# A change to a kernel

A Trainium2 kernel in Tile. Each change is traced through the code before it is run; then its result is given, and at the end why.

## The inputs

From the reference program:

~~~python
D_MODEL = 1024
BATCH = 1
SEQ = 512
DEPTH = 2
GRID_W = 64
CTX_LEN = 256
N_MIXERS = 2
EXPAND = 2
E_WIDTH = EXPAND * D_MODEL
HEAD_K = 128
N_HEADS = E_WIDTH // HEAD_K
HEAD_V = E_WIDTH // N_HEADS
CHUNK = 16
CONV_W = 31
EPS = 1e-6
kernel_name = "hgrn2_conformer_hybrid_dit"
_first_inputs = setup_inputs
_narrow_inputs = setup_inputs
_drawn_inputs = setup_inputs
def setup_inputs(seed: int = 0) -> dict:
    key = jax.random.key(seed)
    ks = jax.random.split(key, 20)
    n_a = (DEPTH + 1) // 2
    n_b = DEPTH // 2
    f32 = jnp.float32
    def w(k, shape, fan_in):
        return jax.random.normal(k, shape, f32) * fan_in ** -0.5
    def small(k, shape, s=0.02):
        return jax.random.normal(k, shape, f32) * s
    return {
        "x": jax.random.normal(ks[0], (BATCH, SEQ, D_MODEL), f32),
        "c": jax.random.normal(ks[1], (BATCH, D_MODEL), f32),
        "ctx": jax.random.normal(ks[2], (BATCH, CTX_LEN, D_MODEL), f32),
        "c_ctx": jax.random.normal(ks[3], (D_MODEL,), f32),
        "norm_g": 1.0 + small(ks[4], (DEPTH, D_MODEL)),
        "ada_w": w(ks[5], (DEPTH, D_MODEL, 3 * D_MODEL), D_MODEL),
        "ada_b": small(ks[6], (DEPTH, 3 * D_MODEL)),
        "hgrn_w_in": w(ks[7], (n_a, D_MODEL, 5 * E_WIDTH), D_MODEL),
        "hgrn_lb_logits": small(ks[8], (2, n_a, E_WIDTH), 0.1),
        "hgrn_norm_g": 1.0 + small(ks[9], (n_a, HEAD_V)),
        "hgrn_w_out": w(ks[10], (n_a, E_WIDTH, D_MODEL), E_WIDTH),
        "conv_w_in": w(ks[11], (n_b, D_MODEL, 3 * E_WIDTH), D_MODEL),
        "conv_b_in": small(ks[12], (n_b, 3 * E_WIDTH)),
        "conv_dw": w(ks[13], (n_b, CONV_W, E_WIDTH), CONV_W),
        "conv_dw_b": small(ks[14], (n_b, E_WIDTH)),
        "conv_ln_g": 1.0 + small(ks[15], (n_b, E_WIDTH)),
        "conv_ln_b": small(ks[16], (n_b, E_WIDTH)),
        "conv_w_out": w(ks[17], (n_b, E_WIDTH, D_MODEL), E_WIDTH),
        "conv_b_out": small(ks[18], (n_b, D_MODEL)),
        "final_norm_g": 1.0 + small(ks[19], (D_MODEL,)),
    }
def setup_inputs(seed=0):
    import zlib
    import numpy as np
    out = dict(_first_inputs(seed))
    spreads = {}
    factors = {}
    for name, (base, spread) in spreads.items():
        noise = np.random.default_rng([zlib.crc32(name.encode()), seed]).standard_normal(out[name].shape)
        drawn = base * np.exp(spread * noise) if base else spread * noise
        out[name] = __import__('jax').numpy.asarray(drawn.astype(out[name].dtype))
    for name, factor in factors.items():
        out[name] = (out[name] * factor).astype(out[name].dtype)
    return out
def setup_inputs(seed=0):
    out = dict(_narrow_inputs(seed))
    wider = {'ctx': 8.81,
     'c_ctx': 9.73,
     'norm_g': 5.02,
     'hgrn_norm_g': 6.29,
     'conv_b_in': 10.69,
     'conv_dw_b': 8.26,
     'conv_ln_g': 9.41,
     'conv_ln_b': 11.87,
     'conv_b_out': 6.23,
     'final_norm_g': 3.16}
    for name, times in wider.items():
        mean = out[name].mean()
        out[name] = (mean + times * (out[name] - mean)).astype(out[name].dtype)
    return out
def setup_inputs(seed=0):
    import zlib
    import numpy as np
    out = dict(_drawn_inputs(seed))
    spreads = {}
    factors = {}
    for name, (base, spread) in spreads.items():
        noise = np.random.default_rng([zlib.crc32(name.encode()), seed]).standard_normal(out[name].shape)
        drawn = base * np.exp(spread * noise) if base else spread * noise
        out[name] = __import__('jax').numpy.asarray(drawn.astype(out[name].dtype))
    for name, factor in factors.items():
        out[name] = (out[name] * factor).astype(out[name].dtype)
    return out
~~~

## The kernel

This version passes the check below. Parts that the changes do not touch are left out, as marked.

~~~python
from contextlib import ExitStack
import numpy as np
import concourse.bass as bass
import concourse.tile as tile
from concourse import mybir
from concourse._compat import with_exitstack
F32 = mybir.dt.float32
F32R = mybir.dt.float32r
U8 = mybir.dt.uint8
AF = mybir.ActivationFunctionType
ALU = mybir.AluOpType
PSUM = bass.MemoryType.PSUM
P = 128
D = 1024
KD = D // P
L = 512
LC = 256
LT = L + LC
E2 = 2048
NH = 16
NB = L // P
CH = 16
NCH = L // CH
EPS = 1e-6
GRID = 64
ROWS = L // GRID
TAPS = 31
NDFT = 79
NR = 1 + 3 * ((NDFT - 1) // 2)
EMAX = 2.0 ** 60
ZMIN = -41.0
ADA_F32 = 3
C_RESET = 0
C_PRE = C_RESET + L
C_SUF = C_PRE + 256
C_IDN = C_SUF + 256
C_MASK = C_IDN + P
C_FWD = C_MASK + 5 * P
C_INV = C_FWD + P
C_TAP = C_INV + GRID
C_END = C_TAP + P
def cut(ap, offset, dims):
    return bass.AP(tensor=ap.tensor, offset=ap.offset + offset, ap=[ap.ap[0]] + [list(d) for d in dims])
@with_exitstack
def hybrid_kernel(ctx: ExitStack, tc: tile.TileContext, xT, ctxT, cvec, consts, norm_g, ada_b, ada_a, ada_c,
                  lb_logits, w_in, w_v, hnorm_g, w_out, c_in, c_bab, c_gate, c_dw, c_cols, c_out, c_outb, out):
    nc = tc.nc
    mm = nc.tensor.matmul
    act = nc.scalar.activation
    V = nc.vector
    G = nc.gpsimd
    nc.scalar.add_instruction(mybir.InstLoadActFuncSet(name=f"I-{nc.next_id()}", act_func_set_id=6, ins=[], outs=[], engine=mybir.EngineType.Activation))
    cpool = ctx.enter_context(tc.tile_pool(name="cpool", bufs=1))
    wpool = ctx.enter_context(tc.tile_pool(name="wpool", bufs=3))
    l0 = ExitStack()
    ps_p = l0.enter_context(tc.tile_pool(name="ps_p", bufs=3, space=PSUM))
    ps_s = l0.enter_context(tc.tile_pool(name="ps_s", bufs=2, space=PSUM))
    ps_o = l0.enter_context(tc.tile_pool(name="ps_o", bufs=1, space=PSUM))
    ps_m = l0.enter_context(tc.tile_pool(name="ps_m", bufs=2, space=PSUM))
    p0 = l0.enter_context(tc.tile_pool(name="p0", bufs=1))
    x_sb = cpool.tile([P, KD, L], F32, name="x_sb")
    h_hi = cpool.tile([P, KD, L], F32R, name="h_hi")
    h_lo = cpool.tile([P, KD, L], F32R, name="h_lo")
    cv = cpool.tile([P, KD, 2], F32, name="cv")
# ... lines 65 to 67 left out
    kc = p0.tile([P, C_MASK], F32, name="kc")
# ... lines 69 to 73 left out
    ng = cpool.tile([P, 2, KD], F32, name="ng")
    nc.gpsimd.dma_start(out=ng, in_=norm_g)
    ab = cpool.tile([P, 2, 24], F32, name="ab")
    nc.gpsimd.dma_start(out=ab, in_=ada_b)
    hng = cpool.tile([P, 1], F32, name="hng")
    lbl = cpool.tile([P, 2, NH], F32, name="lbl")
    ccols = cpool.tile([P, 5, NH], F32, name="ccols")
    outb = cpool.tile([P, 2, KD], F32, name="outb")
    ones = cpool.tile([P, P], F32, name="ones")
    V.memset(ones, 1.0)
    eps = cpool.tile([P, 1], F32, name="eps")
    V.memset(eps, EPS)
    zeros = cpool.tile([1, P], F32R, name="zeros")
    V.memset(zeros.bitcast(F32), 0.0)
    V.tensor_copy(out=zeros, in_=zeros.bitcast(F32))
    def sigmoid_of_exp(t, pool_min=True):
        (G if pool_min else V).tensor_scalar(out=t, in0=t, scalar1=EMAX, scalar2=None, op0=ALU.min)
        act(out=t, in_=t, func=AF.Ln, bias=1.0)
        act(out=t, in_=t, func=AF.Exp, scale=-1.0)
    sc = cpool.tile([P, KD, 2], F32, name="sc")
    act(out=sc, in_=cv, func=AF.Exp, scale=-1.0)
    sigmoid_of_exp(sc, False)
    V.tensor_tensor(out=sc, in0=sc, in1=cv, op=ALU.mult)
    sc4 = cpool.tile([P, KD, 4], F32R, name="sc4")
    V.tensor_copy(out=sc4[:, :, 0:2], in_=sc)
    V.tensor_tensor(out=sc4[:, :, 2:4], in0=sc, in1=sc4[:, :, 0:2].bitcast(F32), op=ALU.subtract)
    mod_s = cpool.tile([P, KD, 2], F32, name="mod_s")
    mod_g = cpool.tile([P, KD, 2], F32, name="mod_g")
    ab1 = cpool.tile([P, KD], F32, name="ab1")
    V.tensor_scalar(out=ab1, in0=ab[:, 0, KD:2 * KD], scalar1=1.0, scalar2=None, op0=ALU.add)
    def split(pool, raw, shape, name, lo_eng, tags, bufs):
        hi = pool.tile([P] + shape, F32R, name=f"{name}_hi", tag=tags[0], bufs=bufs)
        act(out=hi, in_=raw, func=AF.Copy)
        lo = pool.tile([P] + shape, F32R, name=f"{name}_lo", tag=tags[1], bufs=bufs)
        lo_eng.tensor_tensor(out=lo, in0=raw, in1=hi.bitcast(F32), op=ALU.subtract)
        return hi, lo
    def ada_start(jj, pool, sel):
        ps = ps_m.tile([P, 512], F32, name=f"adaps{jj}", tag="ms")
        for kk in range(4):
            raw = pool.tile([P, 2, 512], F32, name=f"ada{jj}_{kk}", tag="araw", bufs=6)
            nc.sync.dma_start(out=raw, in_=ada_a[jj, kk])
            if jj < ADA_F32:
                for k in range(2):
                    mm(ps[0:2], lhsT=sc[:, 2 * kk + k, :], rhs=raw[:, k, :], start=(kk == 0 and k == 0), stop=(kk == 3 and k == 1))
                continue
            hi, lo = split(pool, raw, [2, 512], f"ada{jj}_{kk}", V if kk % 2 else G, ("ahi", "alo"), 3)
            for k in range(2):
                mm(ps[0:4], lhsT=sc4[:, 2 * kk + k, :], rhs=hi[:, k, :], start=(kk == 0 and k == 0), stop=False)
            for k in range(2):
                mm(ps[0:2], lhsT=sc4[:, 2 * kk + k, 0:2], rhs=lo[:, k, :], start=False, stop=(kk == 3 and k == 1))
        n = 2 if jj < ADA_F32 else 4
        row = pool.tile([4, 512], F32, name=f"adarow{jj}", tag="adarow", bufs=2)
        V.tensor_copy(out=row[0:n], in_=ps[0:n])
        pt_ = ps_m.tile([P, 512], F32, name=f"adat{jj}", tag="ms")
# ... lines 128 to 134 left out
    adac = cpool.tile([P, 32], F32, name="adac")
    def ada_piece(src, col, psp=ps_m):
        raw = wpool.tile([P, KD, P], F32, name=f"adb{col}", tag="raw")
        nc.sync.dma_start(out=raw, in_=src)
        acc = wpool.tile([P, P], F32, name=f"adacc{col}", tag="adacc", bufs=2)
        V.tensor_scalar(out=acc, in0=raw[:, 0, :], scalar1=sc[:, 0, 0:1], scalar2=None, op0=ALU.mult)
        for k in range(1, KD):
            V.scalar_tensor_tensor(out=acc, in0=raw[:, k, :], scalar=sc[:, k, 0:1], in1=acc, op0=ALU.mult, op1=ALU.add)
        ps = psp.tile([P, 512], F32, name=f"adbps{col}", tag="ms")
        mm(ps[:, 0:1], lhsT=acc, rhs=ones[:, 0:1], start=True, stop=True)
        lay, c0 = (0, 16 + col) if col < 8 else (1, col - 8)
        V.tensor_tensor(out=adac[:, col:col + 1], in0=ps[:, 0:1], in1=ab[:, lay, c0:c0 + 1], op=ALU.add)
    def rms_rstd(src, T, pool, psp, name):
        acc = pool.tile([P, T], F32, name=f"{name}_acc", tag=f"acc{T}", bufs=1)
        for k in range(KD):
# ... lines 150 to 152 left out
            sq = pool.tile([P, T], F32, name=f"{name}_sq{k}", tag=f"sq{T}", bufs=2)
            act(out=sq, in_=src[k], func=AF.Square)
            V.tensor_tensor(out=acc, in0=acc, in1=sq, op=ALU.add)
        ps = psp.tile([P, 512], F32, name=f"{name}_ss", tag="ms")
        mm(ps[:, :T], lhsT=ones, rhs=acc, start=True, stop=True)
        act(out=acc, in_=ps[:, :T], func=AF.Ln, scale=1.0 / D, bias=eps)
        act(out=acc, in_=acc, func=AF.Exp, scale=-0.5)
        return acc
    def modulate(t, k, gcol, scol, hi, lo):
        act(out=hi[:, k, :], in_=t, func=AF.Identity, scale=gcol, bias=scol)
        V.tensor_scalar(out=t, in0=t, scalar1=gcol, scalar2=scol, op0=ALU.mult, op1=ALU.add)
        V.tensor_tensor(out=lo[:, k, :], in0=t, in1=hi[:, k, :].bitcast(F32), op=ALU.subtract)
    def wpiece(src, shape, name, lo_eng):
        raw = wpool.tile([P] + shape, F32, name=f"{name}_raw", tag="raw")
        nc.sync.dma_start(out=raw, in_=src)
        return split(wpool, raw, shape, name, lo_eng, ("whi", "wlo"), 3)
    with l0:
        hc_hi = p0.tile([P, KD, LC], F32R, name="hc_hi")
        hc_lo = p0.tile([P, KD, LC], F32R, name="hc_lo")
        masks = p0.tile([P, 5, P], U8, name="masks")
        a1s = [p0.tile([P, L], F32, name=f"a1_{i}") for i in range(2)]
        a2s = [p0.tile([P, L], F32, name=f"a2_{i}") for i in range(1)]
        for t in a1s + a2s:
            V.memset(t, 0.0)
        with tc.tile_pool(name="pinit", bufs=1) as pi:
            mk = pi.tile([P, 5, P], F32, name="mk")
            nc.gpsimd.dma_start(out=mk, in_=consts[:, C_MASK:C_FWD].rearrange("p (a b) -> p a b", a=5))
            V.tensor_copy(out=masks, in_=mk)
            sel = pi.tile([4, 2], F32, name="sel")
            V.tensor_tensor(out=sel, in0=ident[0:4, 0:2], in1=ident[0:4, 2:4], op=ALU.add)
            rs = rms_rstd([x_sb[:, k, :] for k in range(KD)], L, pi, ps_m, "rx")
            wfirst, early, done = {}, [], {}
            for jj in range(4):
                ada_start(jj, pi, sel)
                if jj == 0:
                    c_sb = pi.tile([P, KD, LC], F32, name="c_sb")
                    for i in range(2):
                        nc.sync.dma_start(out=c_sb[:, 4 * i:4 * i + 4, :], in_=ctxT[:, 4 * i:4 * i + 4, :])
                    rc = rms_rstd([c_sb[:, k, :] for k in range(KD)], LC, pi, ps_m, "rc")
                else:
                    raw = pi.tile([P, KD, P], F32, name=f"wz0_{jj}_raw", tag="araw", bufs=6)
                    nc.sync.dma_start(out=raw, in_=w_in[2 + (jj - 1) % 2, 0, (jj - 1) // 2])
                    wfirst[jj - 1] = split(wpool, raw, [KD, P], f"wz0_{jj}", V, ("whi", "wlo"), 3)
                    early.append(ps_p.tile([P, 512], F32, name=f"pzs{jj}", tag="pj"))
                for k in (2 * jj, 2 * jj + 1):
                    t = pi.tile([P, L], F32, name=f"xn{k}", tag="nn", bufs=KD)
                    V.tensor_tensor(out=t, in0=x_sb[:, k, :], in1=rs, op=ALU.mult)
                    modulate(t, k, mod_g[:, k, 0:1], mod_s[:, k, 0:1], h_hi, h_lo)
                    G.tensor_tensor(out=c_sb[:, k, :], in0=c_sb[:, k, :], in1=rc, op=ALU.mult)
                    modulate(c_sb[:, k, :], k, mod_g[:, k, 1:2], mod_s[:, k, 1:2], hc_hi, hc_lo)
                for i, ps in enumerate(early):
                    hi, lo = wfirst[i]
                    for k in range(done.get(i, 0), 2 * jj + 2):
                        mm(ps, lhsT=hi[:, k, :], rhs=h_hi[:, k, :], start=(k == 0), stop=False)
                        mm(ps, lhsT=hi[:, k, :], rhs=h_lo[:, k, :], start=False, stop=False)
                        mm(ps, lhsT=lo[:, k, :], rhs=h_hi[:, k, :], start=False, stop=(k == KD - 1))
                    done[i] = 2 * jj + 2
            nc.sync.dma_start(out=hng, in_=hnorm_g)
# ... lines 211 to 213 left out
            lb = cpool.tile([P, 2, NH], F32, name="lb")
            lbe = cpool.tile([P, 2, NH], F32, name="lbe")
            V.tensor_tensor(out=lbe, in0=lbl, in1=lbl, op=ALU.subtract)
            act(out=lbe, in_=lbe, func=AF.Exp)
            V.reciprocal(out=lb, in_=lbe)
            V.tensor_tensor(out=lbe, in0=lbe, in1=lb, op=ALU.mult)
            V.tensor_tensor(out=lb, in0=lbe, in1=lbe, op=ALU.subtract)
            lb1 = cpool.tile([P, 2, NH], F32, name="lb1")
            V.tensor_scalar(out=lb1, in0=lb, scalar1=-1.0, scalar2=1.0, op0=ALU.mult, op1=ALU.add)
            lnl = cpool.tile([P, 2, NH], F32, name="lnl")
            V.tensor_scalar(out=lnl, in0=lb1, scalar1=1.0 / EMAX, scalar2=None, op0=ALU.max)
            act(out=lnl, in_=lnl, func=AF.Ln)
        pt = l0.enter_context(tc.tile_pool(name="pt", bufs=1))
        def proj(w, rhi, rlo, T, name):
            hi, lo = w
            ps = ps_p.tile([P, 512], F32, name=name, tag="pj")
            for k in range(KD):
                mm(ps[:, :T], lhsT=hi[:, k, :], rhs=rhi[:, k, :], start=(k == 0), stop=False)
                mm(ps[:, :T], lhsT=hi[:, k, :], rhs=rlo[:, k, :], start=False, stop=False)
            for k in range(KD):
                mm(ps[:, :T], lhsT=lo[:, k, :], rhs=rhi[:, k, :], start=False, stop=(k == KD - 1))
            return ps
        def proj_v(ws, lhi, llo, t, name):
            ps = ps_p.tile([P, 512], F32, name=name, tag="pj")
            c = slice(t * P, (t + 1) * P)
            for k in range(KD):
                hi, lo = ws[k // 4]
                mm(ps[:, :256], lhsT=lhi[:, k, c], rhs=hi[:, k % 4, :], start=(k == 0), stop=False)
                mm(ps[:, :256], lhsT=llo[:, k, c], rhs=hi[:, k % 4, :], start=False, stop=False)
            for k in range(KD):
                hi, lo = ws[k // 4]
                mm(ps[:, :256], lhsT=lhi[:, k, c], rhs=lo[:, k % 4, :], start=False, stop=(k == KD - 1))
            return ps
        def silu_of(ps, t, name):
            e = pt.tile([P, L], F32, name=f"{name}_e", tag="se", bufs=2)
            V.tensor_scalar(out=t, in0=ps, scalar1=ZMIN, scalar2=None, op0=ALU.max)
            act(out=e, in_=t, func=AF.Exp, scale=-1.0)
            act(out=e, in_=e, func=AF.Ln, bias=1.0)
            act(out=e, in_=e, func=AF.Exp, scale=-1.0)
            V.tensor_tensor(out=t, in0=t, in1=e, op=ALU.mult)
        og = {}
        def gla(h, j, sg, qs, v, gs):
            n = f"h{h}"
            sigmoid_of_exp(sg)
            gt = pt.tile([P, 2, LT], F32, name=f"{n}_gt", tag="gt", bufs=1)
            for d in range(2):
                act(out=gt[:, d, :], in_=sg[:, d, :], func=AF.Ln, scale=lb1[:, d, h:h + 1], bias=lb[:, d, h:h + 1])
            V.tensor_tensor_scan(out=gt[:, 0, 0:L], data0=reset, data1=gt[:, 0, 0:L], initial=0.0, op0=ALU.mult, op1=ALU.add)
            V.tensor_tensor_scan(out=gt[:, 1, 0:L][:, ::-1], data0=reset, data1=gt[:, 1, 0:L][:, ::-1], initial=0.0,
                                 op0=ALU.mult, op1=ALU.add)
            ec = pt.tile([P, 2, LC], F32, name=f"{n}_ec", tag="ec", bufs=1)
            G.memset(ec[:, 0, LC - 1:LC], 0.0)
            G.memset(ec[:, 1, 0:1], 0.0)
            cm1 = ones[:, 0:1]
            V.tensor_tensor_scan(out=ec[:, 0, 0:LC - 1][:, ::-1], data0=cm1.broadcast_to([P, LC - 1]),
                                 data1=gt[:, 0, L + 1:LT][:, ::-1], initial=0.0, op0=ALU.mult, op1=ALU.add)
            V.tensor_tensor_scan(out=ec[:, 1, 1:LC], data0=cm1.broadcast_to([P, LC - 1]), data1=gt[:, 1, L:LT - 1], initial=0.0,
                                 op0=ALU.mult, op1=ALU.add)
            for d in range(2):
                act(out=ec[:, d], in_=ec[:, d], func=AF.Exp, bias=lnl[:, d, h:h + 1])
            V.scalar_tensor_tensor(out=ec, in0=sg[:, :, L:LT], scalar=1.0, in1=ec, op0=ALU.subtract, op1=ALU.mult, reverse0=True)
            pst_ = ps_m.tile([P, 4, P], F32, name=f"{n}_ct", tag="ms")
            for d in range(2):
                for t in range(2):
                    mm(pst_[:, 2 * d + t, :], lhsT=ec[:, d, t * P:(t + 1) * P], rhs=ident, start=True, stop=True)
            act(out=ec, in_=cut(pst_, 0, [[LC, 2], [1, LC]]), func=AF.Copy)
            S = pt.tile([P, 2, NB, P], F32, name=f"{n}_S", tag="S", bufs=1)
            cj = slice(j * P, (j + 1) * P)
            for d in range(2):
                p_ = ps_m.tile([P, 512], F32, name=f"{n}_s0{d}", tag="ms")
                for t in range(2):
                    mm(p_[:, :P], lhsT=ec[:, d, t * P:(t + 1) * P], rhs=v[:, NB + t, cj], start=(t == 0), stop=(t == 1))
                act(out=S[:, d, 0 if d == 0 else NB - 1, :], in_=p_[:, :P], func=AF.Copy)
            g0 = gt[:, 0, :]
            tot = pt.tile([P, 258], F32, name=f"{n}_tot", tag="tot", bufs=1)
            G.memset(tot[:, 0:258:257], 0.0)
            ref = pt.tile([P, 2, 2, NCH], F32, name=f"{n}_ref", tag="ref", bufs=1)
            for d in range(2):
                te = cut(g0, d * LT + (CH - 1 if d == 0 else 0), [[0, 4], [CH, NCH]])
                V.tensor_copy(out=cut(tot, 1 + d * 128, [[NCH, 4], [1, NCH]]), in_=te)
            rr = cut(g0, CH // 2, [[LT - 1, 2], [CH, NCH]])
            te2 = cut(tot, 1, [[128, 2], [1, NCH]])
            G.tensor_tensor(out=ref[:, 1], in0=te2, in1=rr, op=ALU.subtract)
            pre = pt.tile([P, 2, 4, NCH], F32, name=f"{n}_pre", tag="pre", bufs=1)
            suf = pt.tile([P, 2, 4, NCH], F32, name=f"{n}_suf", tag="suf", bufs=1)
# ... lines 299 to 303 left out
            fac = pt.tile([P, 2, 2, 4, NCH], F32, name=f"{n}_fac", tag="fac", bufs=1)
            for d in range(2):
                a, b = (pre, suf) if d == 0 else (suf, pre)
                rd = cut(g0, d * (LT - 1) + CH // 2, [[0, 4], [CH, NCH]])
                gd = cut(ref, 64 + d * NCH, [[0, 4], [1, NCH]])
                G.tensor_tensor(out=fac[:, 0, d], in0=a[:, d], in1=rd, op=ALU.add)
                G.tensor_tensor(out=fac[:, 1, d], in0=b[:, d], in1=gd, op=ALU.add)
            act(out=fac, in_=fac, func=AF.Exp)
            dec = pt.tile([P, 2, NB], F32, name=f"{n}_dec", tag="dec", bufs=1)
            for d in range(2):
                o = d * 128 + (7 if d == 0 else 0)
                G.tensor_tensor(out=dec[:, d], in0=cut(fac, o + 3 * NCH, [[8, NB]]), in1=cut(fac, 256 + o, [[8, NB]]), op=ALU.mult)
            f16 = pt.tile([P, NCH], F32, name=f"{n}_f16", tag="f16", bufs=1)
            G.tensor_tensor(out=cut(f16, 0, [[2, 16]]), in0=cut(fac, 256, [[2, 16]]), in1=cut(fac, 1, [[2, 16]]), op=ALU.mult)
            G.tensor_tensor(out=cut(f16, 1, [[2, 16]]), in0=cut(fac, 256 + 128 + 1, [[2, 16]]), in1=cut(fac, 128, [[2, 16]]), op=ALU.mult)
            V.tensor_copy(out=ref[:, 0], in_=rr)
            gx = cut(g0, 0, [[LT, 2], [CH, NCH], [1, CH]])
            V.tensor_tensor(out=gx, in0=gx, in1=cut(ref, 0, [[NCH, 2], [1, NCH], [0, CH]]), op=ALU.subtract)
            df = gt[:, :, 0:L]
            qh = pt.tile([P, 2, L], F32, name=f"{n}_qh", tag="qh", bufs=1)
            kh = pt.tile([P, 2, L], F32, name=f"{n}_kh", tag="kh", bufs=1)
            act(out=qh, in_=df, func=AF.Exp)
            for d in range(2):
                act(out=kh[:, d], in_=df[:, d], func=AF.Exp, scale=-1.0, bias=lnl[:, d, h:h + 1])
            V.tensor_tensor(out=qh, in0=qh, in1=cut(qs, 0, [[0, 2], [1, L]]), op=ALU.mult)
            V.scalar_tensor_tensor(out=kh, in0=sg[:, :, 0:L], scalar=1.0, in1=kh, op0=ALU.subtract, op1=ALU.mult, reverse0=True)
            kb = pt.tile([P, 2, 3 * P], F32, name=f"{n}_kb", tag="kb", bufs=1)
            V.tensor_tensor(out=cut(kb, 0, [[3 * P, 2], [CH, 24], [1, CH]]), in0=cut(kh, 0, [[L + P, 2], [CH, 24], [1, CH]]),
                            in1=cut(fac, 256 + 3 * NCH, [[128 + 8, 2], [1, 24], [0, CH]]), op=ALU.mult)
            for d in range(2):
                p_ = ps_m.tile([P, 512], F32, name=f"{n}_kt{d}", tag="ms")
# ... lines 335 to 337 left out
                p2 = ps_m.tile([P, 512], F32, name=f"{n}_pp{d}", tag="ms")
# ... lines 339 to 341 left out
                for i in range(3):
                    if d == 0:
                        src, dst, pb, db = i, i + 1, i, i
                    else:
                        src, dst, pb, db = 3 - i, 2 - i, 2 - i, 3 - i
                    V.scalar_tensor_tensor(out=S[:, d, dst, :], in0=S[:, d, src, :], scalar=dec[:, d, db:db + 1],
                                           in1=kb[:, d, pb * P:(pb + 1) * P], op0=ALU.mult, op1=ALU.add)
            a1, a2 = a1s[h % 2], a2s[0]
            for lev in (2, 1, 0):
# ... lines 351 to 353 left out
                kl = pt.tile([P, L], F32, name=f"{n}_kl{lev}", tag="lk", bufs=2)
# ... lines 355 to 358 left out
                else:
                    ql = pt.tile([P, L], F32, name=f"{n}_ql{lev}", tag="lq", bufs=2)
# ... lines 361 to 368 left out
                p_ = ps_s.tile([P, 512], F32, name=f"{n}_sc{lev}", tag="sc")
                for b in range(NB):
                    bs = slice(b * P, (b + 1) * P)
                    if lev == 0:
                        qq = cut(qh, L + b * P, [[2 * CH, 4], [CH - L, 2], [1, CH]])
                    else:
                        qq = ql[:, bs]
                    mm(p_[:, bs], lhsT=kl[:, bs], rhs=qq, start=True, stop=True)
                V.copy_predicated(out=cut(a1, 0, [[P, NB], [1, P]]), mask=cut(masks, lev * P, [[0, NB], [1, P]]), data=cut(p_, 0, [[P, NB], [1, P]]))
            for d in range(2):
                p_ = ps_s.tile([P, 512], F32, name=f"{n}_dg{d}", tag="sc")
                for b in range(NB):
                    bs = slice(b * P, (b + 1) * P)
                    mm(p_[:, bs], lhsT=kh[:, d, bs], rhs=qh[:, d, bs], start=True, stop=True)
                if d == 0:
                    V.copy_predicated(out=cut(a1, 0, [[P, NB], [1, P]]), mask=cut(masks, 3 * P, [[0, NB], [1, P]]), data=cut(p_, 0, [[P, NB], [1, P]]))
                else:
                    V.copy_predicated(out=cut(a2, 0, [[P, NB], [1, P]]), mask=cut(masks, 4 * P, [[0, NB], [1, P]]), data=cut(p_, 0, [[P, NB], [1, P]]))
            A = pt.tile([P, L], F32, name=f"{n}_A", tag="lq", bufs=2)
            G.tensor_tensor(out=A, in0=a1, in1=a2, op=ALU.add)
            qv = cut(qh, 0, [[L, 2], [CH, NCH], [1, CH]])
            V.tensor_tensor(out=qv, in0=qv,
                            in1=cut(fac, 3 * NCH, [[128, 2], [1, NCH], [0, CH]]), op=ALU.mult)
            po = ps_o.tile([P, 512], F32, name=f"{n}_o", tag="o")
            mm(po, lhsT=zeros, rhs=h_hi[0:1, 0, :], start=True, stop=False)
            for b in range(NB):
                bs = slice(b * P, (b + 1) * P)
                mm(po[:, bs], lhsT=v[:, b, cj], rhs=A[:, bs], start=False, stop=False)
                for d in range(2):
                    mm(po[:, bs], lhsT=S[:, d, b, :], rhs=qh[:, d, bs], start=False, stop=(b == NB - 1 and d == 1))
            sq = pt.tile([P, L], F32, name=f"{n}_sq", tag="osq", bufs=1)
            act(out=sq, in_=po, func=AF.Square)
            pr = ps_m.tile([P, 512], F32, name=f"{n}_ms", tag="ms")
            mm(pr, lhsT=ones, rhs=sq, start=True, stop=True)
            act(out=sq, in_=pr, func=AF.Ln, scale=1.0 / P, bias=eps)
            act(out=sq, in_=sq, func=AF.Exp, scale=-0.5)
            V.tensor_tensor(out=sq, in0=sq, in1=po, op=ALU.mult)
            V.scalar_tensor_tensor(out=sq, in0=sq, scalar=hng, in1=gs, op0=ALU.mult, op1=ALU.mult)
            hi = pt.tile([P, L], F32R, name=f"{n}_oh", tag="oh", bufs=4)
            lo = pt.tile([P, L], F32R, name=f"{n}_ol", tag="ol", bufs=4)
            act(out=hi, in_=sq, func=AF.Copy)
            V.tensor_tensor(out=lo, in0=sq, in1=hi.bitcast(F32), op=ALU.subtract)
            og[h] = (hi, lo)
        def out_proj(hs):
            n = len(hs)
            for mq in range(4):
                hi, lo = wpiece(w_out[mq, :, hs[0]:hs[0] + n, :], [n, 256], f"wo{hs[0]}_{mq}", V)
                for mi in range(2):
                    m = mq * 2 + mi
                    c = slice(mi * P, (mi + 1) * P)
                    ps = ps_p.tile([P, 512], F32, name=f"op{hs[0]}_{m}", tag="pj")
                    for i, h in enumerate(hs):
                        mm(ps, lhsT=hi[:, i, c], rhs=og[h][0], start=(i == 0), stop=False)
                        mm(ps, lhsT=hi[:, i, c], rhs=og[h][1], start=False, stop=False)
                        mm(ps, lhsT=lo[:, i, c], rhs=og[h][0], start=False, stop=(i == n - 1))
                    V.scalar_tensor_tensor(out=x_sb[:, m, :], in0=ps, scalar=adac[:, m:m + 1], in1=x_sb[:, m, :], op0=ALU.mult,
                                           op1=ALU.add)
        for gi in range(8):
            sgs = [pt.tile([P, 2, LT], F32, name=f"sg{gi}_{j}", tag="sg", bufs=2) for j in range(2)]
            for j in range(2):
                for d in range(2):
                    if gi == 0 and 2 * j + d < 3:
                        w, ps = wfirst[2 * j + d], early[2 * j + d]
                    else:
                        w = wpiece(w_in[2 + d, gi, j], [KD, P], f"wz{gi}_{d}{j}", V)
                        ps = proj(w, h_hi, h_lo, L, f"pz{gi}_{d}{j}")
                    act(out=sgs[j][:, d, 0:L], in_=ps, func=AF.Exp, scale=-1.0)
                    ps = proj(w, hc_hi, hc_lo, LC, f"pc{gi}_{d}{j}")
                    act(out=sgs[j][:, d, L:LT], in_=ps[:, :LC], func=AF.Exp, scale=-1.0)
            qss = []
            for j in range(2):
                w = wpiece(w_in[0, gi, j], [KD, P], f"wq{gi}_{j}", V)
                ps = proj(w, h_hi, h_lo, L, f"pq{gi}_{j}")
                qs = pt.tile([P, L], F32, name=f"qs{gi}_{j}", tag="qs", bufs=2)
                silu_of(ps, qs, f"q{gi}_{j}")
                qss.append(qs)
            ws = [wpiece(w_v[gi, kh], [4, 256], f"wv{gi}_{kh}", V) for kh in range(2)]
            v = pt.tile([P, 6, 256], F32, name=f"v{gi}", tag="v", bufs=2)
            for t in range(6):
                if t < NB:
                    ps = proj_v(ws, h_hi, h_lo, t, f"pv{gi}_{t}")
                else:
                    ps = proj_v(ws, hc_hi, hc_lo, t - NB, f"pv{gi}_{t}")
                act(out=v[:, t, :], in_=ps[:, :256], func=AF.Copy)
            gss = []
            for j in range(2):
                w = wpiece(w_in[4, gi, j], [KD, P], f"wg{gi}_{j}", V)
                ps = proj(w, h_hi, h_lo, L, f"pg{gi}_{j}")
                gs = pt.tile([P, L], F32, name=f"gs{gi}_{j}", tag="gs", bufs=2)
                silu_of(ps, gs, f"g{gi}_{j}")
                gss.append(gs)
            if gi % 2 == 0 and gi:
                out_proj(list(range(2 * gi - 4, 2 * gi)))
            for j in range(2):
                gla(2 * gi + j, j, sgs[j], qss[j], v, gss[j])
            for col in range(*((0, 4, 8, 11, 14, 17, 20, 22, 24)[gi:gi + 2])):
                ada_piece(ada_c[col], col)
        out_proj([12, 13])
        out_proj([14, 15])
    with ExitStack() as l1:
        pa = l1.enter_context(tc.tile_pool(name="pa", bufs=4, space=PSUM))
        pf = l1.enter_context(tc.tile_pool(name="pf", bufs=2, space=PSUM))
        pm = l1.enter_context(tc.tile_pool(name="pm", bufs=2, space=PSUM))
        p1 = l1.enter_context(tc.tile_pool(name="p1", bufs=1))
        m1 = p1.tile([P, KD], F32, name="m1")
        V.tensor_scalar(out=m1, in0=adac[:, 16:24], scalar1=1.0, scalar2=None, op0=ALU.add)
        V.tensor_tensor(out=m1, in0=m1, in1=ng[:, 1, :], op=ALU.mult)
        with tc.tile_pool(name="pmod", bufs=1) as pd:
            xg = []
            for k in range(KD):
                t = pd.tile([P, L], F32, name=f"xg{k}", tag="nn", bufs=KD)
                act(out=t, in_=x_sb[:, k, :], func=AF.Copy, scale=m1[:, k:k + 1])
                xg.append(t)
            rs = rms_rstd([x_sb[:, k, :] for k in range(KD)], L, pd, pm, "r1")
            for k in range(KD):
                V.tensor_tensor(out=xg[k], in0=xg[k], in1=rs, op=ALU.mult)
                act(out=h_hi[:, k, :], in_=xg[k], func=AF.Identity, bias=adac[:, 8 + k:9 + k])
                V.scalar_tensor_tensor(out=h_lo[:, k, :], in0=xg[k], scalar=adac[:, 8 + k:9 + k], in1=h_hi[:, k, :].bitcast(F32),
                                       op0=ALU.add, op1=ALU.subtract)
        fraw = p1.tile([P, P], F32, name="fraw")
        nc.gpsimd.dma_start(out=fraw, in_=consts[:, C_FWD:C_INV])
        f_hi = p1.tile([P, P], F32R, name="f_hi")
        f_lo = p1.tile([P, P], F32R, name="f_lo")
        V.tensor_copy(out=f_hi, in_=fraw)
        V.tensor_tensor(out=f_lo, in0=fraw, in1=f_hi.bitcast(F32), op=ALU.subtract)
        inv = p1.tile([P, GRID], F32, name="inv")
        nc.gpsimd.dma_start(out=inv, in_=consts[:, C_INV:C_TAP])
        tap = p1.tile([P, P], F32, name="tap")
        nc.gpsimd.dma_start(out=tap, in_=consts[:, C_TAP:C_END])
        y = []
        s1 = p1.tile([P, L], F32, name="s1")
        with tc.tile_pool(name="pu", bufs=1) as pu:
            for g in range(4):
                bb = pu.tile([P, 2, 512], F32, name=f"bb{g}", tag="bb", bufs=1)
                nc.gpsimd.dma_start(out=bb, in_=c_bab[:, :, g * 512:(g + 1) * 512].partition_broadcast(P))
                dw = pu.tile([TAPS, 512], F32, name=f"dw{g}", tag="dw", bufs=1)
                nc.gpsimd.dma_start(out=dw, in_=c_dw[:, g * 512:(g + 1) * 512])
                wt = pu.tile([P, 512], F32, name=f"wt{g}", tag="wt", bufs=1)
                ps = pm.tile([P, 512], F32, name=f"wtp{g}", tag="ms")
                mm(ps[:NR], lhsT=tap[:TAPS, :NR], rhs=dw, start=True, stop=True)
                act(out=wt[:NR], in_=ps[:NR], func=AF.Copy)
                sgl = [pu.tile([P, 512], F32, name=f"sgl{g}_{t}", tag="sgl", bufs=4) for t in range(NB)]
                uh = [pu.tile([P, 512], F32R, name=f"uh{g}_{t}", tag="uh", bufs=4) for t in range(NB)]
                ul = [pu.tile([P, 512], F32R, name=f"ul{g}_{t}", tag="ul", bufs=4) for t in range(NB)]
                for part in (1, 0):
                    pss = [pa.tile([P, 512], F32, name=f"pa{part}_{g}_{t}", tag="pa") for t in range(NB)]
                    for kq in range(4):
                        hi, lo = wpiece(c_in[part, g, kq], [2, 512], f"ci{part}_{g}_{kq}", V if kq % 2 else G)
                        for t in range(NB):
                            c = slice(t * P, (t + 1) * P)
                            for k in range(2):
                                mm(pss[t], lhsT=h_hi[:, 2 * kq + k, c], rhs=hi[:, k, :], start=(kq == 0 and k == 0), stop=False)
                                mm(pss[t], lhsT=h_lo[:, 2 * kq + k, c], rhs=hi[:, k, :], start=False, stop=False)
                            for k in range(2):
                                mm(pss[t], lhsT=h_hi[:, 2 * kq + k, c], rhs=lo[:, k, :], start=False, stop=(kq == 3 and k == 1))
                    for t in range(NB):
                        if part == 1:
                            V.tensor_tensor(out=sgl[t], in0=pss[t], in1=bb[:, 1, :], op=ALU.add)
                            act(out=sgl[t], in_=sgl[t], func=AF.Sigmoid)
                        else:
                            ta = pu.tile([P, 512], F32, name=f"ta{g}_{t}", tag="ta", bufs=2)
# ... lines 530 to 533 left out
                pr = [pu.tile([P, 512], F32, name=f"pr{g}_{r}", tag="pr", bufs=8) for r in range(ROWS)]
                for r in range(ROWS):
                    ps = pf.tile([P, 512], F32, name=f"pf{g}_{r}", tag="pf")
# ... lines 537 to 541 left out
                for i in range(4):
                    ct = 4 * g + i
                    ps = pm.tile([P, 512], F32, name=f"pi{ct}", tag="ms")
                    for r in range(ROWS):
                        mm(ps[:, r * GRID:(r + 1) * GRID], lhsT=pr[r][:NR, i * P:(i + 1) * P], rhs=inv[:NR, :], start=True, stop=True)
                    y.append(p1.tile([P, L], F32, name=f"y{ct}", tag="y", bufs=NH))
                    act(out=y[ct], in_=ps, func=AF.Identity, bias=ccols[:, 0, ct:ct + 1])
                    if ct == 0:
                        V.tensor_copy(out=s1, in_=y[0])
                    else:
                        V.tensor_tensor(out=s1, in0=s1, in1=y[ct], op=ALU.add)
                ada_piece(ada_c[24 + 2 * g], 24 + 2 * g, pm)
                ada_piece(ada_c[25 + 2 * g], 25 + 2 * g, pm)
        pg = l1.enter_context(tc.tile_pool(name="pg", bufs=1))
        gb = pg.tile([P, KD], F32, name="gb")
        V.tensor_tensor(out=gb, in0=adac[:, 24:32], in1=outb[:, 0, :], op=ALU.mult)
        for m in range(KD):
            act(out=x_sb[:, m, :], in_=x_sb[:, m, :], func=AF.Identity, bias=gb[:, m:m + 1])
        ps = pm.tile([P, 512], F32, name="mean", tag="ms")
        mm(ps, lhsT=ones, rhs=s1, start=True, stop=True)
        mean = pg.tile([P, L], F32, name="mean_sb")
        act(out=mean, in_=ps, func=AF.Copy, scale=1.0 / E2)
        s2 = [pg.tile([P, L], F32, name=f"s2_{i}") for i in range(2)]
        for ct in range(NH):
# ... lines 566 to 569 left out
            else:
                sq = pg.tile([P, L], F32, name=f"sq{ct}", tag="lsq", bufs=4)
                act(out=sq, in_=y[ct], func=AF.Square)
                eng.tensor_tensor(out=acc, in0=acc, in1=sq, op=ALU.add)
        ps = pm.tile([P, 512], F32, name="var", tag="ms")
        mm(ps, lhsT=ones, rhs=s2[0], start=True, stop=False)
        mm(ps, lhsT=ones, rhs=s2[1], start=False, stop=True)
        rstd = pg.tile([P, L], F32, name="rstd")
        act(out=rstd, in_=ps, func=AF.Ln, scale=1.0 / E2, bias=eps)
        act(out=rstd, in_=rstd, func=AF.Exp, scale=-0.5)
        for ct in range(NH):
            V.tensor_tensor(out=y[ct], in0=y[ct], in1=rstd, op=ALU.mult)
            V.tensor_scalar(out=y[ct], in0=y[ct], scalar1=ccols[:, 2, ct:ct + 1], scalar2=ccols[:, 3, ct:ct + 1],
                            op0=ALU.mult, op1=ALU.add)
            s = pg.tile([P, L], F32, name=f"ys{ct}", tag="lsq", bufs=4)
# ... lines 585 to 587 left out
        for ct in range(NH):
            w = wpiece(c_gate[ct], [KD, P], f"cg{ct}", G)
            ps = pa.tile([P, 512], F32, name=f"pgt{ct}", tag="pa")
            for k in range(KD):
                mm(ps, lhsT=w[0][:, k, :], rhs=h_hi[:, k, :], start=(k == 0), stop=False)
                mm(ps, lhsT=w[0][:, k, :], rhs=h_lo[:, k, :], start=False, stop=False)
            for k in range(KD):
                mm(ps, lhsT=w[1][:, k, :], rhs=h_hi[:, k, :], start=False, stop=(k == KD - 1))
            gate = pg.tile([P, L], F32, name=f"gate{ct}", tag="gate", bufs=NH)
            act(out=gate, in_=ps, func=AF.Sigmoid, bias=ccols[:, 1, ct:ct + 1])
            V.scalar_tensor_tensor(out=gate, in0=ps, scalar=ccols[:, 1, ct:ct + 1], in1=gate, op0=ALU.add, op1=ALU.mult)
            V.tensor_tensor(out=gate, in0=gate, in1=y[ct], op=ALU.mult)
            zhi.append(p1.tile([P, L], F32R, name=f"zhi{ct}", tag="y", bufs=NH))
            act(out=zhi[ct], in_=gate, func=AF.Copy)
            zlo.append(pg.tile([P, L], F32R, name=f"zlo{ct}", tag="zlo", bufs=NH))
            V.tensor_tensor(out=zlo[ct], in0=gate, in1=zhi[ct].bitcast(F32), op=ALU.subtract)
        fs = pg.tile([P, L], F32, name="fs")
        for mq in range(4):
            ps2 = [pa.tile([P, 512], F32, name=f"cop{mq}_{mi}", tag="pa") for mi in range(2)]
            for kq in range(4):
                hi, lo = wpiece(c_out[mq, :, 4 * kq:4 * kq + 4, :], [4, 256], f"co{mq}_{kq}", V if kq % 2 else G)
                for mi in range(2):
                    c = slice(mi * P, (mi + 1) * P)
# ... lines 611 to 617 left out
            for mi in range(2):
# ... lines 619 to 623 left out
                else:
                    sq = pg.tile([P, L], F32, name=f"fsq{m}", tag="lsq", bufs=4)
                    act(out=sq, in_=x_sb[:, m, :], func=AF.Square)
                    if m < KD - 1:
                        V.tensor_tensor(out=fs, in0=fs, in1=sq, op=ALU.add)
                act(out=x_sb[:, m, :], in_=x_sb[:, m, :], func=AF.Copy, scale=outb[:, 1, m:m + 1])
        pss = pf.tile([P, 512], F32, name="fss", tag="pf")
        mm(pss, lhsT=ones, rhs=fs, start=True, stop=False)
        mm(pss, lhsT=ones, rhs=sq, start=False, stop=True)
        act(out=rstd, in_=pss, func=AF.Ln, scale=1.0 / D, bias=eps)
        act(out=rstd, in_=rstd, func=AF.Exp, scale=-0.5)
        for m in range(KD):
            (G if m % 3 == 2 else V).tensor_tensor(out=x_sb[:, m, :], in0=x_sb[:, m, :], in1=rstd, op=ALU.mult)
            nc.sync.dma_start(out=out[:, m, :], in_=x_sb[:, m, :])
def _constants():
# ... lines 639 to 658 left out
    B = np.concatenate([np.ones((1, GRID)), ur + ui, ur, ui])
    A = np.concatenate([np.ones((1, TAPS)), wr, wi - wr, wr + wi])
    cr, ci = 2 * np.cos(au) / n, -2 * np.sin(au) / n
    C = np.concatenate([np.ones((1, GRID)) / n, cr + ci, ci, -cr])
# ... lines 663 to 665 left out
    k[:TAPS, C_TAP:C_TAP + NR] = A.T
    return k
def _layout(x, c, ctx, c_ctx, norm_g, ada_w, ada_b, hgrn_w_in, hgrn_lb_logits, hgrn_norm_g, hgrn_w_out, conv_w_in, conv_b_in,
            conv_dw, conv_dw_b, conv_ln_g, conv_ln_b, conv_w_out, conv_b_out, final_norm_g):
    def cols(a, n):
        return a.reshape(a.shape[:-1] + (n, P))
    d = {}
    d["xT"] = x[0].T.reshape(KD, P, L).transpose(1, 0, 2)
    d["ctxT"] = ctx[0].T.reshape(KD, P, LC).transpose(1, 0, 2)
    d["cvec"] = np.stack([c[0], c_ctx]).reshape(2, KD, P).transpose(2, 1, 0)
    d["consts"] = _constants()
# ... lines 677 to 681 left out
    d["lb_logits"] = hgrn_lb_logits[:, 0].reshape(2, NH, P).transpose(2, 0, 1)
    d["w_in"] = hgrn_w_in[0].reshape(KD, P, 5, 8, 2, P).transpose(2, 3, 4, 1, 0, 5)
    d["w_v"] = hgrn_w_in[0][:, E2:2 * E2].reshape(2, 4, P, 8, 256).transpose(3, 0, 2, 1, 4)
    d["hnorm_g"] = hgrn_norm_g[0].reshape(P, 1)
# ... lines 686 to 693 left out
    d["c_outb"] = np.stack([conv_b_out[0], final_norm_g]).reshape(2, KD, P).transpose(2, 0, 1)
    return {k: np.ascontiguousarray(v) for k, v in d.items()}
def kernel(**inputs):
    import concourse.bacc as _bacc
    from concourse.bass_utils import run_bass_kernel_spmd as _run
    arrays = {f"in_{k}": v for k, v in _layout(**{k: np.asarray(v) for k, v in inputs.items()}).items()}
    nc = _bacc.Bacc("TRN2", target_bir_lowering=False, num_devices=1)
    args = [nc.dram_tensor(k, v.shape, mybir.dt.from_np(v.dtype), kind="ExternalInput").ap() for k, v in arrays.items()]
    args.append(nc.dram_tensor("out_0", (P, KD, L), F32, kind="ExternalOutput").ap())
    with tile.TileContext(nc, schedule_with_timeline_sim=True) as tc:
        hybrid_kernel(tc, *args)
    r = _run(nc, [arrays], core_ids=[0])
    got = np.asarray(r.results[0]["out_0"])
    return np.ascontiguousarray(got.transpose(1, 0, 2).reshape(D, L).T)[None]
~~~

## The check

Each version is built for the chip and then run in the instruction-level simulator with its race detector on. The run must end, and the outputs must be finite and agree with the reference within bounds. A version can fail by a data race, a semaphore race, a deadlock, NaN or inf, wrong values, a read of memory that it has not written, or a refusal by the build. The simulator fills memory that was never written with NaN and refuses most reads of bytes that still belong to an earlier tile. Tile gives a tile its slot at its first write; tiles of one tag take their slots in the order in which the code first writes them, while other ready work may be reordered; a deadlock over slots is found when the kernel is built. The race detector takes semaphore waits and drains, with what follows from them, as order. Queue order serves between TensorE's matmuls and transposes, except in the row-tile case below; on another engine it does not order a compute instruction's write after an earlier compute instruction's read, whatever the distance. It also counts as data races, when nothing orders them, two engines on one PSUM bank and 32-partition quadrant, reads included; two matmuls from different row tiles of one tiling mode into one bank and quadrant; and two Pool instructions in which different Q7 cores both read or both write the same 16 partitions, the cores being counted from each operand's start partition. A wait on an engine's compute instruction covers its earlier compute instructions. Most reads of SBUF or PSUM bytes last written under another tensor's name are refused, padding included.

## Change 1, to the kernel above

~~~diff
--- before.py
+++ after.py
@@ -252,7 +252,7 @@
             act(out=e, in_=e, func=AF.Exp, scale=-1.0)
             V.tensor_tensor(out=t, in0=t, in1=e, op=ALU.mult)
         og = {}
-        def gla(h, j, sg, qs, v, gs):
+        def gla(h, j, sg, qs, v):
             n = f"h{h}"
             sigmoid_of_exp(sg)
             gt = pt.tile([P, 2, LT], F32, name=f"{n}_gt", tag="gt", bufs=1)
@@ -396,6 +396,9 @@
                 mm(po[:, bs], lhsT=v[:, b, cj], rhs=A[:, bs], start=False, stop=False)
                 for d in range(2):
                     mm(po[:, bs], lhsT=S[:, d, b, :], rhs=qh[:, d, bs], start=False, stop=(b == NB - 1 and d == 1))
+            return po
+        def readout(h, po, gs):
+            n = f"h{h}"
             sq = pt.tile([P, L], F32, name=f"{n}_sq", tag="osq", bufs=1)
             act(out=sq, in_=po, func=AF.Square)
             pr = ps_m.tile([P, 512], F32, name=f"{n}_ms", tag="ms")
@@ -423,25 +426,25 @@
                         mm(ps, lhsT=lo[:, i, c], rhs=og[h][0], start=False, stop=(i == n - 1))
                     V.scalar_tensor_tensor(out=x_sb[:, m, :], in0=ps, scalar=adac[:, m:m + 1], in1=x_sb[:, m, :], op0=ALU.mult,
                                            op1=ALU.add)
-        for gi in range(8):
-            sgs = [pt.tile([P, 2, LT], F32, name=f"sg{gi}_{j}", tag="sg", bufs=2) for j in range(2)]
-            for j in range(2):
-                for d in range(2):
-                    if gi == 0 and 2 * j + d < 3:
-                        w, ps = wfirst[2 * j + d], early[2 * j + d]
-                    else:
-                        w = wpiece(w_in[2 + d, gi, j], [KD, P], f"wz{gi}_{d}{j}", V)
-                        ps = proj(w, h_hi, h_lo, L, f"pz{gi}_{d}{j}")
-                    act(out=sgs[j][:, d, 0:L], in_=ps, func=AF.Exp, scale=-1.0)
-                    ps = proj(w, hc_hi, hc_lo, LC, f"pc{gi}_{d}{j}")
-                    act(out=sgs[j][:, d, L:LT], in_=ps[:, :LC], func=AF.Exp, scale=-1.0)
-            qss = []
-            for j in range(2):
-                w = wpiece(w_in[0, gi, j], [KD, P], f"wq{gi}_{j}", V)
-                ps = proj(w, h_hi, h_lo, L, f"pq{gi}_{j}")
-                qs = pt.tile([P, L], F32, name=f"qs{gi}_{j}", tag="qs", bufs=2)
-                silu_of(ps, qs, f"q{gi}_{j}")
-                qss.append(qs)
+        def proj_z(gi, j):
+            sg = pt.tile([P, 2, LT], F32, name=f"sg{gi}_{j}", tag="sg", bufs=2)
+            for d in range(2):
+                if gi == 0 and 2 * j + d < 3:
+                    w, ps = wfirst[2 * j + d], early[2 * j + d]
+                else:
+                    w = wpiece(w_in[2 + d, gi, j], [KD, P], f"wz{gi}_{d}{j}", V)
+                    ps = proj(w, h_hi, h_lo, L, f"pz{gi}_{d}{j}")
+                act(out=sg[:, d, 0:L], in_=ps, func=AF.Exp, scale=-1.0)
+                ps = proj(w, hc_hi, hc_lo, LC, f"pc{gi}_{d}{j}")
+                act(out=sg[:, d, L:LT], in_=ps[:, :LC], func=AF.Exp, scale=-1.0)
+            return sg
+        def proj_silu(part, gi, j, tag):
+            w = wpiece(w_in[part, gi, j], [KD, P], f"w{tag}{gi}_{j}", V)
+            ps = proj(w, h_hi, h_lo, L, f"p{tag}{gi}_{j}")
+            t = pt.tile([P, L], F32, name=f"{tag}s{gi}_{j}", tag=f"{tag}s", bufs=2)
+            silu_of(ps, t, f"{tag}{gi}_{j}")
+            return t
+        def proj_values(gi):
             ws = [wpiece(w_v[gi, kh], [4, 256], f"wv{gi}_{kh}", V) for kh in range(2)]
             v = pt.tile([P, 6, 256], F32, name=f"v{gi}", tag="v", bufs=2)
             for t in range(6):
@@ -450,21 +453,33 @@
                 else:
                     ps = proj_v(ws, hc_hi, hc_lo, t - NB, f"pv{gi}_{t}")
                 act(out=v[:, t, :], in_=ps[:, :256], func=AF.Copy)
-            gss = []
-            for j in range(2):
-                w = wpiece(w_in[4, gi, j], [KD, P], f"wg{gi}_{j}", V)
-                ps = proj(w, h_hi, h_lo, L, f"pg{gi}_{j}")
-                gs = pt.tile([P, L], F32, name=f"gs{gi}_{j}", tag="gs", bufs=2)
-                silu_of(ps, gs, f"g{gi}_{j}")
-                gss.append(gs)
-            if gi % 2 == 0 and gi:
-                out_proj(list(range(2 * gi - 4, 2 * gi)))
-            for j in range(2):
-                gla(2 * gi + j, j, sgs[j], qss[j], v, gss[j])
-            for col in range(*((0, 4, 8, 11, 14, 17, 20, 22, 24)[gi:gi + 2])):
+            return v
+        for gi in range(8):
+            h = 2 * gi
+            if gi < 7:
+                sgs = [proj_z(gi, j) for j in range(2)]
+                qss = [proj_silu(0, gi, j, "q") for j in range(2)]
+                v = proj_values(gi)
+                gss = [proj_silu(4, gi, j, "g") for j in range(2)]
+                if gi == 1:
+                    out_proj([0, 1])
+                elif gi % 2:
+                    out_proj(list(range(2 * gi - 4, 2 * gi)))
+                for j in range(2):
+                    po = gla(h + j, j, sgs[j], qss[j], v)
+                    readout(h + j, po, gss[j])
+            else:
+                sg, qs = proj_z(gi, 0), proj_silu(0, gi, 0, "q")
+                v = proj_values(gi)
+                po = gla(h, 0, sg, qs, v)
+                sg, qs = proj_z(gi, 1), proj_silu(0, gi, 1, "q")
+                readout(h, po, proj_silu(4, gi, 0, "g"))
+                po = gla(h + 1, 1, sg, qs, v)
+                out_proj([10, 11, 12, 13])
+                readout(h + 1, po, proj_silu(4, gi, 1, "g"))
+                out_proj([14, 15])
+            for col in range(*((0, 8, 10, 13, 16, 19, 22, 24, 24)[gi:gi + 2])):
                 ada_piece(ada_c[col], col)
-        out_proj([12, 13])
-        out_proj([14, 15])
     with ExitStack() as l1:
         pa = l1.enter_context(tc.tile_pool(name="pa", bufs=4, space=PSUM))
         pf = l1.enter_context(tc.tile_pool(name="pf", bufs=2, space=PSUM))
~~~

### Trace

1. Hunks in order.
 - `gla` loses `gs`. It now ends with `return po` (tag "o" in `ps_o`, one slot).
 - The tail of `gla` becomes `readout(h, po, gs)`. It touches tags "osq" (1), "ms" (2), "oh" and "ol" (4 each), and sets `og[h]`.
 - The group loop's projections become `proj_z`, `proj_silu` and `proj_values`. They use tags sg, qs, gs, se, v, raw, whi, wlo and pj.
 - A new loop runs `out_proj` at odd groups, and group 7 has its own order. The `ada_piece` column table changes, and the two trailing `out_proj` calls move inside group 7.

2. Names and shapes of the helpers. `proj_silu(0, gi, j, "q")` builds `wq`, `pq` and `qs` with tag "qs" and bufs 2. With part 4 and "g" it builds `wg`, `pg` and `gs` with tag "gs". These are the same names, parts and slot counts as before. `proj_z(0,0)` takes indices 0 and 1 of `wfirst`/`early`, and `proj_z(0,1)` takes index 2 and then `wpiece`. That is the old order. For `gi < 7` the order is z0, z1, q0, q1, values, g0, g1, also as before. `readout` redefines `n`, and its other names (`hng`, `ones`, `eps`) belong to the enclosing function. No operand or engine differs.

3. Is `adac` written before `out_proj` reads it? `out_proj` reads `adac[:, m:m + 1]` for m = 0..7, and its first call is now at gi = 1. The new table `(0, 8, 10, 13, 16, 19, 22, 24, 24)` gives range(0, 8) at gi = 0, so columns 0..7 are written one group before the first read. The other ranges are 8–9, 10–12, 13–15, 16–18, 19–21 and 22–23, then range(24, 24), which is empty. All of 0..23 is covered once, and 24..31 still come from layer 1. Closed by the first table entry pair.

4. Which heads are summed? gi = 1: [0, 1]. gi = 3: 2..5. gi = 5: 6..9. gi = 7: [10, 11, 12, 13], then [14, 15]. That is sixteen heads, each once. The names `wo0`, `wo2`, `wo6`, `wo10` and `wo14` are distinct. The slice `w_out[mq, :, 10:14, :]` stays within sixteen heads, and its n = 4 matches shape [4, 256]. For n = 2 the first and last matmuls carry `start=(i == 0)` and `stop=(i == n - 1)`. Each update adds into `x_sb`, so only the rounding order changes.

5. Slots of "oh"/"ol", first trips. Heads 0, 1 take two slots at gi = 0. At gi = 1 `out_proj([0, 1])` reads them, and heads 2, 3 take the other two. At gi = 2, heads 4, 5 take the slots of 0 and 1, whose readers come earlier in the code. Middle trip, gi = 3: `out_proj` reads 2..5, then heads 6, 7 take the slots of 2, 3, and at gi = 4 heads 8, 9 take those of 4, 5. At gi = 5, 6..9 are read, and then 10, 11 follow. At gi = 6, heads 12, 13 fill the last two. Through gi = 6 every slot's last reader is earlier in the code than its next writer.

6. Last trip, gi = 7. The call `readout(h, po, proj_silu(4, gi, 0, "g"))` writes head 14's `hi`, the fifth live tile of "oh", while 10, 11, 12 and 13 hold all four slots. Their reader, `out_proj([10, 11, 12, 13])`, comes later in the code, after `gla(h + 1, ...)`. Does this close a cycle? The write of `hi` for head 14 must wait for head 10's release, hence for the `out_proj` matmuls over all four `mq`. What do those matmuls need?
 - `og[10]..og[13]`, written at gi = 5 and 6.
 - Weight tiles `wo10_*` in raw/whi/wlo. The previous users of those tags are `wg7_0`, `wq7_1` and the `wz7` pieces, all consumed by projections earlier than this `hi`. `gla` calls no `wpiece`.
 - "pj" banks. The previous user is `pg7_0`, drained by `silu_of` before head 14's gate multiply.
 - `x_sb` and `adac`, both ready.
 None of these needs head 14's `hi` or `lo`. The waiting ACT copy is not itself a predecessor of the ACT splits in `wpiece`, and other ready work may be ordered ahead of it. The graph has no cycle here.

7. Does `gla(15)`, standing between the two, get stuck and matter? It needs the "o" slot, held by `po` of head 14. The last reader of that tile is `V.tensor_tensor(out=sq, in0=sq, in1=po, op=ALU.mult)`, which precedes the blocked `hi`. The "ms" bank `pr` is released by the Ln before that. "osq" stays held by the blocked `act(out=hi, in_=sq, ...)`, but `gla` does not use "osq". Head 15's `gla` can finish, and `out_proj` does not read its result.

8. Head 15's readout. Its `sq` waits for head 14's `hi` and `lo`, which wait for `out_proj([10, ...])`. `wg7_1` takes weight slots after the `wo10_*` pieces, in code order. Its `hi` takes head 11's slot, released by the same matmuls. `out_proj([14, 15])` then reads both, so the chain runs in one direction.

9. Single "o" slot over the longer life. After `gla(14)` returns, `proj_z(7, 1)`, `proj_silu(0, 7, 1, "q")` and `pg7_0` run while `po` is still held. They use "pj", whose three banks are separate tiles. Since two live tiles do not share a bank, the later TensorE writes do not land on `po`; the Trainium skill's PSUM page describes collisions as arising per bank and quadrant. The accumulation opened by `mm(po, lhsT=zeros, ...)` is not disturbed by a `start` in another bank.

10. Rebinding `sg, qs` at gi = 7. `gla(h, 0, sg, qs, v)` has already been traced with the j = 0 tiles before the names change, and the two slots of "sg" and "qs" hold both. `v` serves j = 0 and j = 1 through `cj`. The `gs` tiles are written by `silu_of` before `readout` reads them.

11. `x_sb` is updated one group earlier than before. Its initial readers (`rms_rstd`, the `xn` multiplies) precede in the code, and Tile records those accesses and emits the waits. The space per pool is unchanged, as no tag or buffer count grew.

12. Weighing. No missing write, bad index or conflicting bank was found. The riskiest new access is head 14's write of "oh"/"ol" ahead of its slot's reader in the code. What closes it is that `out_proj([10, 11, 12, 13])` depends on nothing that waits for it, since the weight and "pj" tags order it after `wg7_0` only. The residual risk is a slot deadlock found by the build if ready later work were not let past that write. The forecast is that the change passes.

Verdict before the run: it passes the check (chance of passing: 80 in 100).

### Result

The version passed the check.

## Why change 1 passed

A near version read memory that it had not written, or went out of bounds:

~~~text
RuntimeError: Attempt to read data for sbuf tensor adac_116 (id: 25) accessed memory that's uninitialized
~~~

From that version to this one:

~~~diff
--- before.py
+++ after.py
@@ -479,5 +479,5 @@
                 readout(h + 1, po, proj_silu(4, gi, 1, "g"))
                 out_proj([14, 15])
-            for col in range(*((0, 4, 8, 12, 15, 18, 21, 24, 24)[gi:gi + 2])):
+            for col in range(*((0, 8, 10, 13, 16, 19, 22, 24, 24)[gi:gi + 2])):
                 ada_piece(ada_c[col], col)
     with ExitStack() as l1:
~~~

The change brings the first `out_proj` forward from gi = 2 to gi = 1. Each call reads `adac[:, m:m + 1]` for m = 0..7, so all eight columns must be written in group 0, because the `ada_piece` loop stands after `out_proj` in the body.

In this version the table `(0, 8, 10, 13, 16, 19, 22, 24, 24)` gives range(0, 8) at gi = 0, and `out_proj([0, 1])` at gi = 1 finds columns 0..7 written.

The near version differs only in `(0, 4, 8, 12, 15, 18, 21, 24, 24)`. There gi = 0 writes columns 0..3, and columns 4..7 are written at gi = 1, after `out_proj` has read them. Tile takes a read that stands earlier in the code as a read before that write, so the read does not wait for it. The message names `adac_116` as uninitialized; the read is likely the `scalar=adac[:, m:m + 1]` operand at m = 4, though the message gives no column.

The version before the change was safe with a similar table because its first `out_proj` came at gi = 2. The rule that a never-written read is refused comes from the check and the message.

The other risk was head 14's "oh" and "ol" tiles, which are written before `out_proj([10, 11, 12, 13])` in the code. That call needs nothing that waits for them.

On a chip. No chip run of this version is shown, and a pass in the simulator leaves that open.

The trace in hindsight. The forecast was right. Step 3 decided it: range(0, 8) at gi = 0 precedes the first read at gi = 1, and the near version's message shows the failure when it does not. The pass settles the doubt left in steps 6 and 12, that the build might not let later ready work past the blocked `hi` of head 14: the build found no slot deadlock. Step 6 rested on that reordering, which the check states. Steps 6 and 7 say that `gla` calls no `wpiece` and does not use "osq"; parts of `gla` are left out, so the printed lines alone do not show this, though the pass agrees with it.

To carry over. When a consumer in a loop body is moved to an earlier iteration, recount which columns the producer at the end of that body has written by then, and check that the schedule table covers every column read.
